# A change to a kernel

A Trainium2 kernel in raw Bass. Each change is traced through the code before it is run; then its result is given, and at the end why.

## The inputs

From the reference program:

~~~python
D_MODEL = 1024
BATCH = 1
SEQ = 512
DEPTH = 1
MEM_LEN = 256
HEAD_DIM = 64
ATTN_WIDTH = D_MODEL // 2
N_Q_HEADS = ATTN_WIDTH // HEAD_DIM
N_KV_HEADS = N_Q_HEADS // 4
Q_PER_KV = N_Q_HEADS // N_KV_HEADS
WINDOW = 128
BLOCK = 128
CONV_CH = D_MODEL // 4
CONV_WIDTH = 31
MEM_WIDTH = D_MODEL // 4
N_MEM_HEADS = MEM_WIDTH // HEAD_DIM
MIX_WIDTH = ATTN_WIDTH + CONV_CH + MEM_WIDTH
ROPE_THETA = 500000.0
ROPE_DIM = HEAD_DIM // 4
D_FF = 256 * math.ceil(8 * D_MODEL / 3 / 256)
EPS = 1e-6
Q_COLS = N_Q_HEADS * HEAD_DIM
KV_COLS = N_KV_HEADS * HEAD_DIM
GLU_COLS = 2 * CONV_CH
MQ_COLS = N_MEM_HEADS * HEAD_DIM
IN_COLS = Q_COLS + 2 * KV_COLS + GLU_COLS + MQ_COLS
SPLITS = [Q_COLS, Q_COLS + KV_COLS, Q_COLS + 2 * KV_COLS, Q_COLS + 2 * KV_COLS + GLU_COLS]
DEPTH_2 = 2
N_MIXERS = 2
N_HEADS = 16
N_KV_HEADS_2 = 4
GROUP = N_HEADS // N_KV_HEADS_2
IDX_HEADS = 8
IDX_DIM = 64
TOPK_MAX = 256
Q_BLOCK = 128
ROPE_THETA_2 = 10000.0
CONV_WIDTH_2 = 3
NORM_EPS = 1e-6
def setup_inputs(seed=0):
    out = dict(first_inputs(seed))
    for name, value in second_inputs(seed + 1).items():
        if name != "x":
            out[name + "_2"] = value
    return out
def setup_inputs(seed=0):
    import zlib
    import numpy as np
    out = dict(_drawn_inputs(seed))
    spreads = {}
    factors = {'g_q': 7.972,
     'g_k': 7.877,
     'sinks': 64.0,
     'b_dw': 3.859,
     'g_conv_ln': 2.918,
     'b_conv_ln': 8.0,
     'g_mem': 8.0,
     'g_mq': 8.0,
     'g_mk': 8.0,
     'norm1_g_2': 4.602,
     'norm2_g_2': 7.299,
     'attn_q_norm_g_2': 8.0,
     'attn_k_norm_g_2': 8.0,
     'idx_k_ln_g_2': 8.0,
     'idx_k_ln_b_2': 8.0}
    for name, (base, spread) in spreads.items():
        noise = np.random.default_rng([zlib.crc32(name.encode()), seed]).standard_normal(out[name].shape)
        drawn = base * np.exp(spread * noise) if base else spread * noise
        out[name] = __import__('jax').numpy.asarray(drawn.astype(out[name].dtype))
    for name, factor in factors.items():
        out[name] = (out[name] * factor).astype(out[name].dtype)
    return out
~~~

## The kernel

This version passes the check below. Parts that the changes do not touch are left out, as marked.

~~~python
from contextlib import ExitStack
import math
import numpy as np
import concourse.bass as bass
from concourse import mybir
ALU = mybir.AluOpType
ACT = mybir.ActivationFunctionType
F32 = mybir.dt.float32
F32R = mybir.dt.float32r
BF16 = mybir.dt.bfloat16
I32 = mybir.dt.int32
AX_X = mybir.AxisListType.X
P = 128
T = 512
D = 1024
KC = D // P
# ... lines 17 to 19 left out
TT = T // P
# ... lines 21 to 23 left out
RING = 4
LEAD = 3
WT = KC * P
DOWN_CUTS = (0, 6, 12, 17, 22)
UP_JOBS = 2 * FC
DOWN_JOBS = 4 * KC
# ... lines 30 to 49 stand in the diff
PAD_A = CONV_A - 1
PAD_B = CONV_B - 1
# ... lines 52 to 60 left out
PI_B = float(np.float32(np.round((TWO_PI - PI_A) * 2 ** 21) / 2 ** 21))
PI_C = float(np.float32(TWO_PI - PI_A - PI_B))
# ... lines 63 to 66 left out
for _name, _n in (("g_ffn1", KC), ("g_mix", KC), ("g_ffn2", KC), ("n1_0", KC), ("n2_0", KC), ("n1_1", KC),
                  ("n2_1", KC), ("g_mem", KC), ("g_q", 1), ("g_k", 1), ("g_mq", 1), ("g_mk", 1), ("g_q2", 1),
                  ("g_k2", 1), ("ln_g", 1), ("ln_b", 1), ("b_dw", 2), ("cln_g", 2), ("cln_b", 2), ("w_dw", 2 * CONV_A),
                  ("sinks", 8), ("conv_w", KC * CONV_B), ("ada_b", 2 * 6 * KC), ("freq_a", 1), ("freq_b", 1), ("sign_a", 1), ("sign_b", 1)):
# ... lines 71 to 80 left out
    def at(self, key):
        assert self.keys[self.given] == key, (key, self.keys[self.given])
        self.given += 1
        return self.sem
def build(nc, A, out):
    ctx = ExitStack()
    with ctx:
# ... lines 88 to 136 left out
        ones = keep("ones", P)
        cols = keep("cols", NCOLS)
        modc = keep("modc", 2 * 6 * KC)
# ... lines 140 to 155 left out
        c_over = over[:, :, KC - 1, :]
        c_apart = ada_raw[:, 2 * T:4 * T].rearrange("p (s t) -> p s t", s=2)
        c_room = nc.dram_tensor("c_room", (P, 2 * T), F32).ap().rearrange("p (s t) -> p s t", s=2)
        ada_tile = (ada_raw[:, 0:2 * T].rearrange("p (s t) -> p s t", s=2), over[:, :, KC - 2, :], over[:, :, KC - 3, :])
        tab_one, tab_two, tab_sin, tab_cos = (ada_raw[:, n * T:(n + 1) * T] for n in range(4))
        def bank(n):
            return ps[:, n * T:(n + 1) * T]
        def chunk(t, k, width=T):
            return t[:, k * width:(k + 1) * width]
        def col(name, n=0, count=1):
            at = COLS[name][0] + n
            return cols[:, at:at + count]
# ... lines 168 to 174 left out
        TILES_A = ["g0", "a0", "kA", "g1", "a1", "vA", "qA0", "qA1", "qA2", "qA3", "mq0", "mq1",
                   "mk0", "mk1", "mv0", "mv1"]
        TILES_B = ["ki", "wi", "qi0", "qi1", "qi2", "qi3", "vB0", "vB1", "kB0", "kB1"] + [f"qB{t}" for t in range(8)]
        first_job, at = {}, 0
        for stage, count in (("ffn0", UP_JOBS + DOWN_JOBS), ("mixA", len(TILES_A)), ("outA", KC),
                             ("ffn1", UP_JOBS + DOWN_JOBS), ("mixB", len(TILES_B)), ("outB", KC),
                             ("ffn2", UP_JOBS + DOWN_JOBS), ("mixC", 3 * KC), ("outC", KC),
                             ("ffn3", UP_JOBS + DOWN_JOBS)):
# ... lines 183 to 217 left out
        ada_done = sem("ada_done")
# ... lines 219 to 243 left out
        RAW = {n: first_job[stage] for n, stage in enumerate(("ffn0", "mixA", "ffn1", "mixB", "ffn2", "mixC", "ffn3"))}
        RAW_PAIRS = {n: 2 if n == 0 else 1 for n in RAW}
# ... lines 246 to 253 stand in the diff
            same = [q for q in range(r) if ADA_SLOTS[q] == ADA_SLOTS[r]]
            return same[-1] if same else None
        def raw_halves(n):
            return (raw2_hi, raw2_lo) if n == 4 else (h_hi, h_lo)
        def shift_of(n):
            return modc[:, 3 * (n - 3) * KC:(3 * (n - 3) + 1) * KC]
        def shift_sum(n, s):
            return tmp[:, 3 * T + s * P:3 * T + s * P + (8 if n == 3 and s == 1 else P)]
# ... lines 262 to 271 left out
        HEADS = [t for t in TILES_A + TILES_B if has_norm(t) or has_rope(t)]
# ... lines 273 to 275 left out
        def step_of_rope(t):
            if t == "ki":
                return 6
            at = (TILES_A if t in TILES_A else TILES_B).index(t)
            return at + 4 if t[0] == "k" else at + 2
# ... lines 281 to 287 stand in the diff
        sq_read = Marks(sem("sq_read"), SQUARES)
        h_scaled = Marks(sem("h_scaled"), SCALED)
# ... lines 290 to 297 left out
        h_roped = Marks(sem("h_roped"), ROPES)
# ... lines 299 to 323 left out
        evac = Marks(sem("evac"), [t for t in TILES_A + TILES_B if is_token_major(t) or t == "ki" or t[0] == "g"])
# ... lines 325 to 406 left out
        TOP_EARLY = sum(before + between for before, between in TOPS_AT.values())
        TAPS_AT = {2: 3, 3: 3, 4: 6, 5: 6, 6: 5, 7: 6, 8: 3, 9: 5, 10: 5, 11: 4, 12: 3}
        LATE_TAPS = 2 * CONV_A - sum(TAPS_AT.values())
# ... lines 410 to 416 left out
        TAB = ["ang", "turns", "whole", "r1p", "r1", "r2p", "r2", "r3p", "r3", "clamp"]
        d_conv = Marks(sem("d_conv"), [(t, c) for c in range(2) for t in range(CONV_A)])
# ... lines 419 to 426 stand in the diff
                        ("tabB", "sin"), ("tabB", "abs"), ("tabB", "cos"), "stdB"])
        shift_acc = Marks(sem("shift_acc"), [(n, q, k) for n in SHIFTED for q in range(2) for k in range(KC)])
        g_misc = Marks(sem("g_misc"), [("tabA", s) for s in ["pos"] + TAB] + ["mem_sq", "mem_sum4", "mem_sum2", "mem_sum"] +
                       [("tabB", s) for s in ["pos"] + TAB])
        p_misc = Marks(sem("p_misc"), ["mem_total", "mem_spread", "conv_total", "conv_var", "conv_spread", "shift3", "ki_total", "shift4", "shift5", "shift6"])
# ... lines 432 to 446 left out
        def after(eng, marks, key):
            eng.wait_ge(marks.sem, marks.value[key])
# ... lines 449 to 469 left out
        def half_of(n, name):
            slot = {"A11": 0, "A12": 0, "S3": 1, "S2": 2, "S4": 2, "S1": 3, "A22": 3}[name]
            at = ((first_job[f"ffn{n}"] + slot) % RING) * WT
            return at + (HW if name in ("A12", "S4", "A22") else 0)
        def raw_half(n, u, which):
            slot = (unit_job(n, u) + which // 2) % RING
# ... lines 476 to 511 left out
        def _(sp):
            def load(first, i, step, src):
                slot, width = first % RING, src.shape[-1]
                sp.wait_ge(w_lo_done, i * step + (first + 1))
                sp.dma_start(w_raw[:, slot * WT:slot * WT + width], src).then_inc(w_in[slot], 16)
# ... lines 517 to 550 left out
            def swap_halves(t):
# ... lines 552 to 564 left out
                for head in range(0, P, HD):
                    for to, of in ((head, head + half), (head + half, head)):
                        sp.dma_start(turned(t)[to:to + half, :], straight(t)[of:of + half, :]).then_inc(rot_sem(t)[0], 16)
# ... lines 568 to 593 left out
        def _(pool):
            def c_again(stage):
                pool.wait_ge(c_stored, 16)
                pool.wait_ge(ada_done, ADA_FIRST[stage])
                pool.dma_start(c_row(stage), c_room).then_inc(c_in, 16)
            def ada_load(r):
                slot = ADA_SLOTS[r]
                if ada_before(r) is not None:
                    pool.wait_ge(ada_done, ada_before(r) + 1)
                pool.dma_start(ada_tile[slot], A["ada_w"][r].rearrange("p (s t) -> p s t", s=2)).then_inc(ada_in[slot], 16)
            def ada_rows(n):
                stage = f"ffn{n}"
                pool.wait_ge(job_done, first_job[stage] + UP_JOBS + RING)
                if n == 0:
                    pool.dma_start(c_over, A["c_row"].rearrange("p (s t) -> p s t", s=2)).then_inc(c_in, 16)
                else:
                    c_again(stage)
                placed = False
                for r in range(ADA_FIRST[stage], ADA_FIRST[stage] + ADA_COUNT[stage]):
# ... lines 613 to 615 left out
                            after(pool, a_misc, (("tabA", "tabB")[n], "cos"))
                    ada_load(r)
# ... lines 618 to 628 stand in the diff
                pool.wait_ge(w_hi_done, first + 1)
                pool.wait_ge(w_lo_done, first + RING)
                for half in range(2):
                    at = slot * WT + half * WT // 2
# ... lines 633 to 635 left out
            def tables(which, positions, freq, turn):
                pool.wait_ge(hid_done, (turn - 1) * FC + 12)
                if turn == 2:
                    after(pool, h_roped, "qA3")
                    pool.wait_ge(ada_done, ADA_FIRST["ffn1"])
# ... lines 641 to 652 left out
                pool.tensor_scalar(tab_two, tab_one, 1.0 / TWO_PI, ROUNDER, ALU.mult, ALU.add).then_inc(did("turns"), 1)
# ... lines 654 to 662 left out
            tables("tabA", "positions", col("freq_a"), 1)
            ada_rows(0)
            for j in range(LEAD):
# ... lines 666 to 671 left out
            def halve_memory(part, done, before):
                after(pool, g_misc, before)
# ... lines 674 to 683 stand in the diff
                    pool.tensor_tensor(qA[:, :], memx[:, :], memx[:, :], ALU.mult).then_inc(g_misc.at("mem_sq"), 1)
                    halve_memory(4, "mem_sum4", "mem_sq")
# ... lines 686 to 688 left out
                if j == 11:
                    after(pool, a_misc, "mem_hi")
# ... lines 691 to 698 stand in the diff
                        after(pool, g_kept, group)
                        to, _ = group_places(True, group)
                        high, _ = group_places(False, group)
                        kept = kept_turned(group).rearrange("p (k t) -> p k t", k=2)
                        pool.tensor_tensor(to, kept, f32(high), ALU.subtract).then_inc(g_low.at(group), 1)
            after(pool, h_roped, "qA3")
            tables("tabB", "positions_2", col("freq_b"), 2)
            ada_rows(1)
            for j in range(LEAD):
                split(first_job["mixB"] + j)
            pool.wait_ge(x_done, 32)
# ... lines 710 to 720 stand in the diff
                    after(pool, i_sum, (1, 5))
                if j == 11:
                    after(pool, i_sum, (2, 1))
# ... lines 724 to 734 stand in the diff
                for n, ((s_hi, s_lo), (m_hi, m_lo)) in enumerate(pairs):
                    if ready:
# ... lines 737 to 739 left out
                    mm = pe.matmul(dest, s_lo, m_hi, start=False, stop=last and n == len(pairs) - 1)
# ... lines 741 to 748 left out
            def norm_total(n):
                pe.wait_ge(ss_done, (KC + 1) * (n + 1))
                for b in range(TT):
                    mm = pe.matmul(bank(6)[:, b:b + 1], ssum[:, b * P:(b + 1) * P], ones[:, 0:1], start=True, stop=True)
                mm.then_inc(total_done, 1)
            def idle(count):
                for _ in range(count):
                    pe.matmul(bank(7)[:, 0:P], ones[:, :], ones[:, :], start=True, stop=True)
            def norm_spread(n):
                if n == 0:
                    pe.wait_ge(identity_in, 16)
                pe.wait_ge(rstd_done, n + 1)
                for b in range(TT):
# ... lines 762 to 776 stand in the diff
                    for k in range(KC):
                        pe.wait_ge(raw_lo_done, n * KC + k + 1)
# ... lines 779 to 784 left out
                        if k < KC - 1 and last:
                            mm.then_inc(raw_read, 1)
                        if (pair, k) == TOTAL_AT.get(n):
# ... lines 788 to 793 stand in the diff
                hid_hi, hid_lo, _, t_hi, t_lo, _, _ = places(n)
                def up(i, first=False, normed_first=None):
# ... lines 796 to 813 left out
                def half_product(dest, name, moving_of, first, last):
# ... lines 815 to 1017 left out
            def pair_score(pair, q_of, k_of, ident, mask):
# ... lines 1019 to 1021 left out
                to = scores_of(pair, n)
# ... lines 1023 to 1047 left out
            def pair_values(pair, pT, width, values_of):
# ... lines 1049 to 1054 left out
                for half in range(2):
                    at = (2 * (X % 2) + half) * width
                    slot = 2 * (X % 2) + half
# ... lines 1058 to 1080 left out
            def betweenA(m, part):
# ... lines 1082 to 1087 left out
                if part == 0 and m == 6:
# ... lines 1089 to 1092 left out
                    mm.then_inc(p_misc.at("mem_total"), 1)
                if part == 1 and m == 7:
# ... lines 1095 to 1099 left out
                    mm.then_inc(p_misc.at("mem_spread"), 1)
# ... lines 1101 to 1103 left out
            def sumsA(u):
                if u == LATE_TAPS + 2:
# ... lines 1106 to 1108 left out
                    mm.then_inc(p_misc.at("conv_total"), 1)
                if u == LATE_TAPS + 9:
# ... lines 1111 to 1113 left out
                    mm.then_inc(p_misc.at("conv_var"), 1)
                if u == len(PAIRS_A) + 2:
# ... lines 1116 to 1121 left out
                    mm.then_inc(p_misc.at("conv_spread"), 1)
# ... lines 1123 to 1171 left out
            def betweenB(m, part):
# ... lines 1173 to 1176 left out
                if part == 0 and m == 3:
                    after(pe, evac, "ki")
                    pe.matmul(bank(6), matsB[:, P:2 * P], kraw[:, :], start=True, stop=True)\
                        .then_inc(p_misc.at("ki_total"), 1)
# ... lines 1181 to 1234 left out
        def _(act):
            def split(first, i, step, width=WT):
                slot = first % RING
                cut = slice(slot * WT, slot * WT + width)
                act.wait_ge(w_in[slot], i * (16 * step // RING) + 16 * (first // RING + 1))
# ... lines 1240 to 1283 left out
            def ffn(n, shift, next_gain=None):
# ... lines 1285 to 1346 left out
                def second_high_of(u, i, which):
                    act.wait_ge(w_sum_done, i * 8 + (4 * nth_unit(n, u) + W_SUM[("S4", "S1")[which]]))
                    act.wait_ge(job_done, i * 4 + (unit_job(n, u - 1) + 1 + which + RING))
                    at, slot = half_of(n, ("S2", "S1")[which]), (unit_job(n, u) + which) % RING
                    act.activation(w_hi[:, at:at + WT], w_raw[:, slot * WT:(slot + 1) * WT], ACT.Copy).then_inc(w_hi_done, 1)
# ... lines 1352 to 1388 left out
                def early_down(s):
                    job, m = J + UP_JOBS + s, nth_unit(n, FC - 1)
                    slot = job % RING
                    act.wait_ge(w_in[slot], 16 * (job // RING + 1))
# ... lines 1393 to 1420 left out
                def down(i, last, by_parts=False, first=False, ends=False):
                    for s in range(8):
# ... lines 1423 to 1426 left out
                        if first and s == 3 and n == 0:
                            act.wait_ge(c_in, 16)
                            act.activation(c_over, c_over, ACT.Silu).then_inc(c_ready, 1)
# ... lines 1430 to 1499 left out
            def query_std(which, count):
                mine = [QUERIES[which == "B"].index(t) for t in TURNED_SQUARES if t[1] == which]
                first, last = 2 * TT * mine[0], 2 * TT * (mine[-1] + 1)
# ... lines 1503 to 1533 left out
            def group_high(group):
                after(act, o_turned, group)
                to, of = group_places(False, group)
                act.activation(to, of, ACT.Copy).then_inc(g_hi.at(group), 1)
# ... lines 1538 to 1556 left out
            act.activation(sink8[:, :], col("sinks", 0, 8), ACT.Copy).then_inc(a_misc.at("sink8"), 1)
# ... lines 1558 to 1684 left out
            attention(PAIRS_B, pB, T, pTB, qscB, lambda u: None)
            after(act, d_misc, "geff1")
            project("outB", 4, geff[:, KC:2 * KC])
            ffn(2, modc[:, 3 * KC:4 * KC], geff[:, 2 * KC:3 * KC])
            norm(5, modc[:, 6 * KC:7 * KC])
            J = first_job["mixC"]
            for i in range(2):
                for q in range(12):
# ... lines 1693 to 1695 left out
                    if (i, q) == (0, 0):
                        after(act, d_misc, "c_scaled")
# ... lines 1698 to 1700 left out
                        act.wait_ge(z_done, i * 4 + (l + 1))
                        act.activation(chunk(c_sb, l % 2), bank(q % 4), ACT.Copy).then_inc(c_done, 1)
# ... lines 1703 to 1708 stand in the diff
        @block.vector
        def _(dve):
            def split(first, i=0, step=4, width=WT):
                slot = first % RING
                cut = slice(slot * WT, slot * WT + width)
                dve.wait_ge(w_hi_done, i * step + (first + 1))
                dve.tensor_tensor(w_lo[:, cut], w_raw[:, cut], f32(w_hi[:, cut]), ALU.subtract).then_inc(w_lo_done, 1)
            def lead(first, i=0, step=4):
                if first + LEAD < JOBS or step > 4:
                    split(first + LEAD, i, step)
            def sum_x(r, j, parity):
                dve.wait_ge(sq_done, j + (8 * r + 1))
                dve.wait_ge(ss_done, j + ((KC + 1) * r + 1))
                dve.tensor_tensor(ssum[:, :], ssum[:, :], chunk(tmp, parity), ALU.add).then_inc(ss_done, 1)
# ... lines 1723 to 1726 left out
            def update_x(r, j, b, gates, job, i, step):
                dve.wait_ge(job_done, i * step + (job + 1 + RING))
                here = x[:, bass.ds(j * T, T)]
                dve.scalar_tensor_tensor(here, bank(b), gates[:, bass.ds(j, 1)], here, ALU.mult, ALU.add)\
# ... lines 1731 to 1736 left out
            def shift_through(n, q):
                job, acc = RAW[n] + q, shift_sum(n, q)
                width, at = acc.shape[-1], (job % RING) * WT
                dve.wait_ge(w_hi_done, job + 1)
                for k in range(KC):
                    w = w_raw[:, at + k * width:at + (k + 1) * width]
                    if k == 0:
                        dve.tensor_scalar(acc, w, shift_of(n)[:, 0:1], None, ALU.mult).then_inc(shift_acc.at((n, q, k)), 1)
                    else:
                        after(dve, shift_acc, (n, q, k - 1))
                        dve.scalar_tensor_tensor(acc, w, shift_of(n)[:, k:k + 1], acc, ALU.mult, ALU.add)\
                            .then_inc(shift_acc.at((n, q, k)), 1)
            def norm(n, gain, shift):
# ... lines 1750 to 1767 left out
                for k in range(KC + 1):
# ... lines 1769 to 1777 left out
                    if k:
                        dve.wait_ge(h_hi_done, KC * n + k)
                        dve.scalar_tensor_tensor(chunk(h_lo, k - 1), fresh(n, k - 1, ring), shift[:, k - 1:k],
                                                 f32(chunk(h_hi, k - 1)), ALU.add, ALU.subtract)\
# ... lines 1782 to 1785 left out
                if n in SHIFTED:
                    after(dve, p_misc, f"shift{n}")
                    for s in range(2):
                        width = shift_sum(n, s).shape[-1]
                        copied = dve.tensor_copy(shift_out(n, s)[0:width, :],
                                                 bank(7)[0:width, 8 + 2 * (n - 3) + s:9 + 2 * (n - 3) + s])
                    copied.then_inc(d_misc.at(f"shift{n}"), 1)
                if n % 2 == 0 and n // 2 in SEVEN:
                    dve.tensor_tensor(shift_gap[:, :], shift[:, 0:KC // 2], shift[:, KC // 2:KC], ALU.subtract)\
# ... lines 1795 to 1801 stand in the diff
                at = ADA_FIRST[stage] + r
                slot = ADA_SLOTS[at]
                dve.wait_ge(ada_in[slot], 16 * (ada_used(at) + 1))
                if stage == "ffn0":
# ... lines 1806 to 1813 stand in the diff
                hid_hi, hid_lo, hid_whole, t_hi, t_lo, t_sum, h_whole = places(n)
                def hidden_low(i, u):
# ... lines 1816 to 1819 left out
                def up(i, first=False):
                    for s in range(4):
# ... lines 1822 to 1835 left out
                        elif raw:
# ... lines 1837 to 1844 left out
                            else:
                                after(dve, d_misc, f"shift{2 * n}")
                                dve.scalar_tensor_tensor(chunk(tmp, 2 + u), chunk(tmp, 2 + u), shift_out(2 * n, 1),
                                                         chunk(tmp, u), ALU.add, ALU.mult).then_inc(hid_done, 1)
# ... lines 1849 to 1856 left out
                def t_sums(k):
# ... lines 1858 to 1863 left out
                    dve.scalar_tensor_tensor(t_room(t_sum, k, 2), near[:, high], shift_gap[:, k:k + 1], far[:, high],
                                             ALU.add, ALU.subtract).then_inc(t_sum_done, 1)
                    dve.wait_ge(t_sum_done, first + 1)
                    dve.scalar_tensor_tensor(t_room(t_sum, k, 1), far[:, high], up_shift, t_room(t_sum, k, 0),
                                             ALU.add, ALU.subtract).then_inc(t_sum_done, 1)
                    dve.wait_ge(t_sum_done, first + 3)
                    dve.scalar_tensor_tensor(t_room(t_sum, k, 3), far[:, low], up_shift, t_room(t_sum, k, 1),
                                             ALU.add, ALU.subtract).then_inc(t_sum_done, 1)
# ... lines 1872 to 1875 left out
                def third_sum(u, i):
# ... lines 1877 to 1880 left out
                    dve.tensor_tensor(sum_room(n), raw_half(n, u, 0), raw_half(n, u, 2), ALU.add).then_inc(w_sum_done, 1)
                def first_sum(u, i):
                    dve.wait_ge(w_sum_done, i * 8 + (4 * nth_unit(n, u) + W_SUM["S3"]))
                    dve.tensor_tensor(raw_half(n, u, 2), raw_half(n, u, 2), raw_half(n, u, 3), ALU.add).then_inc(w_sum_done, 1)
                def second_sum(u, i):
                    dve.wait_ge(first_lo_done, i * 2 + (nth_unit(n, u) + 1))
                    dve.wait_ge(w_sum_done, i * 8 + (4 * nth_unit(n, u) + W_SUM["S1"]))
                    dve.tensor_tensor(raw_half(n, u, 0), raw_half(n, u, 0), raw_half(n, u, 2), ALU.add).then_inc(w_sum_done, 1)
                def fourth_sum(u, i):
                    dve.wait_ge(w_sum_done, i * 8 + (4 * nth_unit(n, u) + W_SUM["S2"]))
                    dve.tensor_tensor(raw_half(n, u, 1), raw_half(n, u, 1), raw_half(n, u, 0), ALU.add).then_inc(w_sum_done, 1)
                def first_low_of(u, i):
                    at, slot = half_of(n, "A11"), unit_job(n, u) % RING
# ... lines 1894 to 1901 left out
                def second_low_of(u, i, which):
                    at, slot = half_of(n, ("S2", "S1")[which]), (unit_job(n, u) + which) % RING
# ... lines 1904 to 1913 left out
                def raw_both():
# ... lines 1915 to 1918 left out
                    else:
                        after(dve, d_misc, f"shift{2 * n}")
                        dve.scalar_tensor_tensor(chunk(hid_whole, 0), chunk(tmp, 2), shift_out(2 * n, 1), chunk(tmp, 0),
                                                 ALU.add, ALU.mult).then_inc(hid_done, 1)
# ... lines 1923 to 1929 left out
                def unit(i, e, last=False):
# ... lines 1931 to 1945 left out
                    dve.tensor_tensor(unit_bank(u, "e"), kept_part(u, "S3"), kept_part(u, "S1"), ALU.add).then_inc(up_sum_done, 1)
# ... lines 1947 to 1952 left out
                    dve.tensor_tensor(both, both, gate_banks(u), ALU.add).then_inc(gate_sum_done, 1)
# ... lines 1954 to 1964 left out
                def units():
# ... lines 1966 to 1995 left out
                    unit(UNITS // 2 - 1, 1, last=True)
                def down(i, last, by_parts=False, rows=(0,) * 8):
                    for s in range(8):
                        for r in range(sum(rows[:s]), sum(rows[:s + 1])):
                            ada_row(f"ffn{n}", sum(map(sum, ADA_AT[f"ffn{n}"][:i])) + r)
                        if last and s == 6:
                            if n == 0:
                                gains(0, "n1_0", 1)
# ... lines 2004 to 2014 stand in the diff
                                whole_low(u)
                        if by_parts and s >= 6:
# ... lines 2017 to 2020 left out
                        if s % 4 == 3 and not by_parts:
                            t = s // 4
                            update_x(2 * n + 1, i * 2 + t, 4 + t, gates, J + UP_JOBS + s, i, 8)
                            if n < 3:
# ... lines 2025 to 2031 stand in the diff
                else:
                    up(0, True)
# ... lines 2034 to 2039 left out
                if n < 3:
                    clear_sum(2 * n + 1)
                    for i in range(KC // 2):
                        down(i, i == KC // 2 - 1, by_parts=i == 0 and n in SEVEN, rows=ADA_AT[f"ffn{n}"][i])
# ... lines 2044 to 2048 left out
            def project(stage, r, gates, next_gain):
                J = first_job[stage]
                clear_sum(r)
                for i in range(KC // 4):
                    for s in range(4):
                        if stage == "outC" or i * 4 + s + LEAD >= KC:
                            if i * 4 + s + LEAD == KC:
                                dve.wait_ge(w_lo_done, J + KC + RING)
                            if r >= 4 and i * 4 + s + LEAD in (KC, KC + 1):
# ... lines 2058 to 2071 stand in the diff
                lead(J + 3, KC // 4 - 1)
            def ones_beside(v, count):
# ... lines 2074 to 2081 left out
            def head_norm(t, dest):
                W = M if t[:2] == "mk" else T
                after(dve, h_spread, t)
                if t == "ki":
                    dve.scalar_tensor_tensor(dest, dest, col("ln_g"), bank(5), ALU.mult, ALU.mult)\
                        .then_inc(d_misc.at("ki_g"), 1)
                    after(dve, d_misc, "ki_g")
                    dve.tensor_scalar(dest, dest, col("ln_b"), None, ALU.add).then_inc(h_normed.at(t), 1)
# ... lines 2090 to 2092 left out
            def head_rope(t, rop, dest):
# ... lines 2094 to 2100 left out
                dve.tensor_tensor(dest, chunk(rop, 0), chunk(rop, 1), ALU.add).then_inc(h_roped.at(t), 1)
# ... lines 2102 to 2110 left out
            def pair_max(pair, qns):
                n, q = keys_of(pair), query_column(pair)
                top_, shift = small2(0, pair), small2(1, pair)
# ... lines 2114 to 2124 left out
                if pair[0] != "win":
                    dve.tensor_tensor(shift, top_, qns[:, q:q + 2], ALU.mult).then_inc(u_negmax.at(pair), 1)
# ... lines 2127 to 2132 left out
                dve.scalar_tensor_tensor(shift, sink, -1.0, top_, ALU.mult, ALU.min).then_inc(u_negmax.at(pair), 1)
# ... lines 2134 to 2136 left out
            def keep_turned(pair, pT, width):
                X = PAIRS.index(pair)
# ... lines 2139 to 2159 left out
            def group_low(group):
                after(dve, g_hi, group)
                to, of = group_places(True, group)
                high, _ = group_places(False, group)
                dve.tensor_tensor(to, of, f32(high), ALU.subtract).then_inc(g_lo.at(group), 1)
# ... lines 2165 to 2173 left out
            dve.memset(ones[:, :], 1.0).then_inc(job_done, RING)
# ... lines 2175 to 2205 left out
            def conv_tap(t, c):
                src = glu[:, c * (PAD_A + T) + t:c * (PAD_A + T) + t + T]
                w = col("w_dw", c * CONV_A + t)
                if t == 0:
                    after(dve, glu_done, f"a{c}")
                    dve.tensor_scalar(bank(2 + c), src, w, col("b_dw", c), ALU.mult, ALU.add).then_inc(d_conv.at((t, c)), 1)
                else:
                    after(dve, d_conv, (t - 1, c))
                    dve.scalar_tensor_tensor(chunk(conv, c) if t >= LEAVES_BANK[c] else bank(2 + c), src, w,
                                             chunk(conv, c) if t > LEAVES_BANK[c] else bank(2 + c),
                                             ALU.mult, ALU.add).then_inc(d_conv.at((t, c)), 1)
# ... lines 2217 to 2259 left out
            def conv_part(u):
                if 1 <= u <= LATE_TAPS:
                    conv_tap(CONV_A - LATE_TAPS - 1 + u, 1)
                if u in (LATE_TAPS + 4, LATE_TAPS + 5):
                    after(dve, p_misc, "conv_total")
                    for c in [u - LATE_TAPS - 4]:
                        dve.scalar_tensor_tensor(chunk(conv, c), bank(5), -1.0 / (2 * P), chunk(conv, c), ALU.mult,
                                                 ALU.add).then_inc(d_misc.at(f"ctr{c}"), 1)
                if u == LATE_TAPS + 7:
                    after(dve, a_misc, "conv_sq1")
                    dve.tensor_tensor(chunk(hsA, 0), chunk(hsA, 0), chunk(hsA, 1), ALU.add).then_inc(d_misc.at("conv_sqs"), 1)
                if u == 26:
                    after(dve, a_misc, "conv_std")
                    dve.reciprocal(hrA[:, 64 + 32:64 + 32 + TT], hrA[:, 32:32 + TT]).then_inc(d_misc.at("conv_rstd"), 1)
# ... lines 2274 to 2290 left out
            dve.tensor_tensor(kraw[:, :], bank(0), ssum[:, :], ALU.mult).then_inc(d_misc.at("ki_scaled"), 1)
            dve.tensor_tensor(relu[0:8, 0:T], bank(1)[0:8, :], ssum[0:8, :], ALU.mult).then_inc(d_misc.at("wi_scaled"), 1)
            def index_sum(b, h):
# ... lines 2294 to 2301 left out
                else:
                    after(dve, i_sum, (b, h - 1))
                    dve.scalar_tensor_tensor(s, r, w, s, ALU.mult, ALU.add).then_inc(i_sum.at((b, h)), 1)
# ... lines 2305 to 2320 left out
            ones_beside(vB, 4 * TT).then_inc(d_misc.at("onesB"), 1)
            narrow("B", matsB, ident16B, mask16B)
            done = 0
            for m in range(2, len(TILES_B) + 1):
                if m == 2:
                    after(dve, p_misc, "ki_total")
                    dve.scalar_tensor_tensor(kraw[:, :], bank(6), -1.0 / HD, kraw[:, :], ALU.mult, ALU.add)\
                        .then_inc(d_misc.at("ki_ctr"), 1)
# ... lines 2329 to 2347 left out
            def topB(u):
                if u == 1:
                    head_rope("qB7", ropB, chunk(qB, 7))
                at = TOP_EARLY + sum(n for v, n in TOPS_IN_PAIRS.items() if v < u)
                for b, r in ROUND_LIST[at:at + TOPS_IN_PAIRS.get(u, 0)]:
                    take_top(b, r)
            query_inverse("B", 8 * len(QUERIES[1]), qscB, qnsB)
            attention(PAIRS_B, qnsB, pTB, T, osbB, topB)
            after(dve, d_misc, "geff1")
            project("outB", 4, modc[:, 2 * KC:3 * KC], geff[:, KC:2 * KC])
            ffn(2, geff[:, KC:2 * KC], modc[:, 3 * KC:4 * KC], modc[:, 5 * KC:6 * KC], geff[:, 2 * KC:3 * KC])
            norm(5, geff[:, 2 * KC:3 * KC], modc[:, 6 * KC:7 * KC])
            for l in range(2):
                dve.memset(zc[:, l * (PAD_B + T):l * (PAD_B + T) + PAD_B], 0.0)
            J = first_job["mixC"]
            for i in range(2):
# ... lines 2364 to 2369 stand in the diff
                        dve.tensor_tensor(zc[:, PAD_B:PAD_B + T], bank(1), ssum[:, :], ALU.mult)\
                            .then_inc(d_misc.at("z_scaled"), 1)
# ... lines 2372 to 2374 left out
                    if role == 1:
# ... lines 2376 to 2379 left out
                        if (i, q) == (0, 1):
                            after(dve, d_misc, "z_scaled")
                            dve.scalar_tensor_tensor(z, z, shift_out(5, 1), chunk(c_sb, 0), ALU.add, ALU.mult).then_inc(z_done, 1)
# ... lines 2383 to 2385 left out
                        for t in range(CONV_B):
# ... lines 2387 to 2391 left out
                            else:
                                dve.wait_ge(tap_done, i * 12 + (3 * l + t + 4))
                                dve.scalar_tensor_tensor(y, z, w, y, ALU.mult, ALU.add).then_inc(tap_done, 1)
# ... lines 2395 to 2431 left out
def layout(v):
# ... lines 2433 to 2461 left out
    q, k, vv, u, mq = np.split(w, [512, 640, 768, 1280], axis=1)
# ... lines 2463 to 2465 left out
    w = np.concatenate([ug[:, :P], ua[:, :P], k, ug[:, P:], ua[:, P:], vv, q, mq, g["w_mem_kv"][0]], axis=1)
    a["w_mix"] = tiles(w)
    w = g["w_out"][0]
    a["w_out"] = tiles(np.concatenate([heads_apart(w[:512], 0, order), w[512:]], axis=0))
    w = g["attn_w_in_2"][0]
    q, k, vv, qi, ki, wi = np.split(w, [1024, 1280, 1536, 2048, 2112], axis=1)
    order = [h for pair in range(2) for r in range(4) for h in (8 * pair + r, 8 * pair + 4 + r)]
    q = heads_apart(q, 1, order)
    main = tiles(np.concatenate([ki, ki, qi, vv, k, q], axis=1))
    wt = np.zeros((1, P, WT), np.float32)
    wt[:, :, :KC * 8] = tiles(wi, 8)
    a["w_mix_b"] = np.concatenate([main[0:1], wt, main[1:]], axis=0)
    a["w_out_b"] = tiles(heads_apart(g["attn_w_out_2"][0], 0, order))
    b_gate, c_gate, uu = (tiles(t) for t in np.split(g["conv_w_in_2"][0], 3, axis=1))
# ... lines 2480 to 2486 stand in the diff
    import concourse.bacc as bacc
    from concourse.bass_utils import run_bass_kernel_spmd
    arrays = layout(inputs)
    nc = bacc.Bacc("TRN2", target_bir_lowering=False, num_devices=1)
    aps = {n: nc.dram_tensor(f"in_{n}", a.shape, mybir.dt.from_np(a.dtype), kind="ExternalInput").ap()
# ... lines 2492 to 2496 left out
    return np.ascontiguousarray(got.reshape(D, T).T).reshape(1, T, D)
~~~

## The check

Each version is built for the chip and then run in the instruction-level simulator with its race detector on. The run must end, and the outputs must be finite and agree with the reference within bounds. A version can fail by a data race, a semaphore race, a deadlock, NaN or inf, wrong values, a read of memory that it has not written, or a refusal by the build. The simulator fills memory that was never written with NaN and refuses most reads of bytes that still belong to an earlier tile.

## Change 1, to the kernel above

~~~diff
--- before.py
+++ after.py
@@ -30,20 +30,20 @@
 ADA_ROWS = 2 * 6 * KC
 ADA_AT = {
     "ffn0": ((0, 0, 0, 0, 1, 1, 1, 1), (1, 2, 1, 1, 2, 1, 2, 1), (1, 2, 1, 1, 2, 1, 2, 1), (1, 1, 1, 1, 0, 0, 0, 0)),
-    "outA": ((1, 1, 1, 1, 1, 1, 1, 1),),
-    "ffn1": ((0, 0, 0, 0, 1, 1, 1, 1), (1, 1, 1, 1, 1, 1, 1, 1), (1, 1, 1, 1, 1, 1, 1, 1), (1, 1, 0, 0, 0, 0, 0, 0)),
-    "outB": ((1, 1, 1, 1, 1, 0, 0, 0),),
+    "ffn1": ((0, 0, 0, 0, 1, 1, 1, 1), (1, 1, 1, 1, 1, 2, 1, 1), (1, 1, 1, 1, 1, 2, 1, 1), (1, 1, 0, 0, 0, 0, 0, 0)),
     "ffn2": ((0, 0, 0, 0, 1, 1, 1, 1), (1, 2, 1, 1, 1, 2, 1, 1), (1, 2, 1, 1, 1, 2, 1, 1), (1, 1, 0, 0, 0, 0, 0, 0)),
-    "outC": ((1, 1, 1, 1, 1, 0, 0, 0),),
+    "mixC": ((1, 0, 1) * 5 + (1, 0, 1, 1, 0, 1, 1, 0, 0),),
 }
 ADA_STAGES = list(ADA_AT)
 ADA_COUNT = {stage: sum(map(sum, at)) for stage, at in ADA_AT.items()}
 ADA_FIRST = {stage: sum(ADA_COUNT[t] for t in ADA_STAGES[:n]) for n, stage in enumerate(ADA_STAGES)}
 def ada_slots(stage):
-    if stage[:3] == "out":
+    if stage == "mixC":
         return (0,) * ADA_COUNT[stage]
     late = sum(ADA_AT[stage][3])
     return ((1, 2, 0) * 32)[:ADA_COUNT[stage] - late] + (1, 0, 1, 0)[:late]
+ADA_GROUPS = (0, 1, 4, 7, 2, 3, 5, 6, 8, 10, 9, 11)
+ADA_ORDER = [g * KC + k for g in ADA_GROUPS for k in range(KC)]
 ADA_SLOTS = sum((ada_slots(stage) for stage in ADA_STAGES), ())
 CONV_A = 31
 CONV_B = 3
@@ -246,8 +246,9 @@
         TOTAL_AT = {n: (0, 1) if n else (0, KC - 2) for n in RAW}
         SPREAD_AT = {n: (0, 2) if n else (1, 0) for n in RAW}
         SHIFTED = range(3, 7)
+        LEADS = (2,)
         def c_row(stage):
-            return c_apart if stage[:3] == "out" else c_over
+            return c_apart if stage == "mixC" else c_over
         def ada_used(r):
             return ADA_SLOTS[:r].count(ADA_SLOTS[r])
         def ada_before(r):
@@ -281,7 +282,6 @@
         def ropes_at(tiles, m):
             due = [t for t in tiles if has_rope(t) and step_of_rope(t) == m]
             return sorted(due, key=lambda t: t[0] != "k")
-        ROPES_A = [t for m in range(len(TILES_A) + 4) for t in ropes_at(TILES_A, m)]
         ROPES = [t for tiles in (TILES_A, TILES_B) for m in range(len(tiles) + 4) for t in ropes_at(tiles, m)]
         RINGED = [t for t in HEADS if has_rope(t) and t[0] == "q"]
         h_sq = Marks(sem("h_sq"), SQUARES)
@@ -419,8 +419,8 @@
         d_misc = Marks(sem("d_misc"),
                        ["geff0", "g0_scaled", "a0_scaled", "onesA", "ident16A", "mask16A", "mem_rstd"] +
                        [("mem", k) for k in range(KC)] +
-                       ["qinvA", "qscA", "qnsA", "ctr0", "ctr1", "conv_sqs", "conv_rstd", "conv_n0", "conv_n1", "geff1", "shift3", "ki_scaled", "wi_scaled", "onesB", "ident16B", "mask16B", "ki_ctr", "ki_g",
-                        "qinvB", "qscB", "qnsB", "geff2", "shift4", "geff3", "shift5", "c_scaled", "z_scaled", "shift6"])
+                       ["qinvA", "qscA", "qnsA", "ctr0", "ctr1", "conv_sqs", "conv_rstd", "conv_n0", "conv_n1", "geff1", "geff2", "shift3", "ki_scaled", "wi_scaled", "onesB", "ident16B", "mask16B", "ki_ctr", "ki_g",
+                        "qinvB", "qscB", "qnsB", "shift4", "geff3", "shift5", "c_scaled", "z_scaled", "shift6"])
         a_misc = Marks(sem("a_misc"),
                        ["sink8", ("tabA", "sin"), ("tabA", "abs"), ("tabA", "cos"), "mem_std", "mem_hi", "stdA",
                         "conv_sq0", "conv_sq1", "conv_std", "conv_y0", "conv_y1",
@@ -618,11 +618,6 @@
                     if n == 0 and r == 2:
                         pool.wait_ge(c_ready, 1)
                         pool.dma_start(c_room, c_over).then_inc(c_stored, 16)
-            def ada_beside(stage, tile):
-                if tile == 0:
-                    c_again(stage)
-                if tile < ADA_COUNT[stage]:
-                    ada_load(ADA_FIRST[stage] + tile)
             pool.wait_ge(raw_lo_done, KC)
             def split(first):
                 slot = first % RING
@@ -674,10 +669,6 @@
                 pool.tensor_tensor(qA[:, 0:part * M], qA[:, 0:part * M], qA[:, part * M:2 * part * M], ALU.add)\
                     .then_inc(g_misc.at(done), 1)
             for j in range(LEAD, len(TILES_A) + KC):
-                if j == len(TILES_A):
-                    after(pool, h_roped, ROPES_A[-1])
-                if j - len(TILES_A) - LEAD + 1 >= 0:
-                    ada_beside("outA", j - len(TILES_A) - LEAD + 1)
                 split(first_job["mixA"] + j)
                 if j == 5:
                     pool.wait_ge(stage_in, 32)
@@ -691,8 +682,6 @@
                     for k in range(4):
                         low = pool.tensor_tensor(chunk(mh_lo, k), chunk(memx, k), f32(chunk(mh_hi, k)), ALU.subtract)
                     low.then_inc(mem_low, 1)
-            for tile in range(KC - LEAD + 1, KC):
-                ada_beside("outA", tile)
             def turned_lows():
                 for group in GROUPS:
                     if low_by_pool(group):
@@ -710,11 +699,7 @@
             pool.dma_start(matsB[:, :], A["mats"]).then_inc(stage_in, 16)
             for j in range(LEAD, len(TILES_B) + KC):
                 if j == len(TILES_B) + LEAD:
-                    after(pool, h_roped, "qB7")
-                    ada_beside("outB", 0)
                     turned_lows()
-                if j - len(TILES_B) - LEAD + 1 > 0:
-                    ada_beside("outB", j - len(TILES_B) - LEAD + 1)
                 if j == 9:
                     after(pool, h_roped, "qi3")
                 if j == 10:
@@ -724,11 +709,11 @@
                 if 15 <= j <= 20:
                     after(pool, h_roped, f"qB{j - 15}")
                 split(first_job["mixB"] + j)
-            for tile in range(KC - LEAD + 1, KC):
-                ada_beside("outB", tile)
+            after(pool, h_roped, "qB7")
             ada_rows(2)
-            for tile in range(KC):
-                ada_beside("outC", tile)
+            c_again("mixC")
+            for r in range(ADA_COUNT["mixC"]):
+                ada_load(ADA_FIRST["mixC"] + r)
         @block.tensor
         def _(pe):
             def product(ready, dest, pairs, first, last):
@@ -762,15 +747,15 @@
                     mm = pe.matmul(bank(6)[:, b * P:(b + 1) * P], token_rstd[:, b:b + 1].to_broadcast([P, P]), identity[:, :],
                                    start=True, stop=True)
                 mm.then_inc(spread_done, 1)
+            def shift_total(n):
+                after(pe, shift_acc, (n, 1, KC - 1))
+                for s in range(2):
+                    acc = shift_sum(n, s)
+                    mm = pe.matmul(bank(7)[0:acc.shape[-1], 8 + 2 * (n - 3) + s:9 + 2 * (n - 3) + s], acc, ones[:, 0:1],
+                                   start=True, stop=True)
+                mm.then_inc(p_misc.at(f"shift{n}"), 1)
             def first_two(js, n, pairs=1):
                 hi, lo = raw_halves(n)
-                if n in SHIFTED:
-                    after(pe, shift_acc, (n, 1, KC - 1))
-                    for s in range(2):
-                        acc = shift_sum(n, s)
-                        mm = pe.matmul(bank(7)[0:acc.shape[-1], 8 + 2 * (n - 3) + s:9 + 2 * (n - 3) + s], acc, ones[:, 0:1],
-                                       start=True, stop=True)
-                    mm.then_inc(p_misc.at(f"shift{n}"), 1)
                 for pair in range(pairs):
                     last = pair == pairs - 1
                     take(js + 2 * pair + 1)
@@ -788,6 +773,8 @@
                             norm_total(n)
                         if (pair, k) == SPREAD_AT.get(n):
                             norm_spread(n)
+                        if n in SHIFTED and (pair, k) == (0, KC - 2):
+                            shift_total(n)
             def ffn(n):
                 J = first_job[f"ffn{n}"]
                 N = 2 * n
@@ -1703,6 +1690,7 @@
                     if role == 2:
                         act.wait_ge(y_done, i * 4 + (l + 3))
                         act.activation(y_hi[:, bass.ds(i * (4 * T) + l * T, T)], chunk(tap, l % 2), ACT.Copy).then_inc(y_hi_done, 1)
+            act.wait_ge(ada_done, ADA_ROWS)
             after(act, d_misc, "geff3")
             project("outC", 6, geff[:, 3 * KC:4 * KC])
             ffn(3, modc[:, 9 * KC:10 * KC])
@@ -1795,7 +1783,7 @@
                         .then_inc(shift_gap_done, 1)
                     dve.wait_ge(shift_gap_done, SEVEN.index(n // 2) + 1)
             def gains(n, g, scale_at):
-                dve.wait_ge(ada_done, (scale_at + 1) * KC)
+                dve.wait_ge(ada_done, (ADA_GROUPS.index(scale_at) + 1) * KC)
                 dve.scalar_tensor_tensor(geff[:, n * KC:(n + 1) * KC], modc[:, scale_at * KC:(scale_at + 1) * KC], 1.0,
                                          col(g, 0, KC), ALU.add, ALU.mult).then_inc(d_misc.at(f"geff{n}"), 1)
             def ada_row(stage, r):
@@ -1806,8 +1794,9 @@
                     dve.wait_ge(c_ready, 1)
                 else:
                     dve.wait_ge(c_in, 16 * (ADA_STAGES.index(stage) + 1))
-                dve.tensor_tensor_reduce(ada_tile[slot], ada_tile[slot], c_row(stage), 1.0, col("ada_b", at), ALU.mult, ALU.add,
-                                         modc[:, at:at + 1]).then_inc(ada_done, 1)
+                to = ADA_ORDER[at]
+                dve.tensor_tensor_reduce(ada_tile[slot], ada_tile[slot], c_row(stage), 1.0, col("ada_b", to), ALU.mult, ALU.add,
+                                         modc[:, to:to + 1]).then_inc(ada_done, 1)
             def ffn(n, gain, shift, gates, next_gain=None):
                 norm(2 * n, gain, shift)
                 J = first_job[f"ffn{n}"]
@@ -2004,11 +1993,12 @@
                                 dve.wait_ge(c_stored, 16)
                             elif n == 1:
                                 gains(1, "n2_0", 4)
+                                gains(2, "n1_1", 7)
                             elif n == 2:
                                 gains(3, "n2_1", 10)
                         if last and n in (1, 2) and 8 - LEAD <= s < 10 - LEAD:
                             shift_through(2 * n + 1, s - (8 - LEAD))
-                        if not (last and (n != 2 and s >= 8 - LEAD or s == 7)):
+                        if not (last and (n not in LEADS and s >= 8 - LEAD or s == 7)):
                             split(J + UP_JOBS + s + LEAD, i, 8, down_width(s, by_parts, last))
                         if by_parts and s < 4:
                             for u in range(6 + 4 * s, 10 + 4 * s):
@@ -2025,7 +2015,7 @@
                                 sum_x(2 * n + 1, i * 2 + t, t)
                             if next_gain is not None:
                                 raw_low(2 * n + 1, i * 2 + t, next_gain)
-                        if last and n == 2 and s == 7:
+                        if last and n in LEADS and s == 7:
                             split(J + UP_JOBS + s + LEAD, i, 8)
                 if n in SEVEN:
                     units()
@@ -2058,14 +2048,10 @@
                                 shift_through(r, i * 4 + s + LEAD - KC)
                             if i * 4 + s < KC - 1:
                                 lead(J + s, i)
-                        for q in range(ADA_AT[stage][0][i * 4 + s]):
-                            ada_row(stage, sum(ADA_AT[stage][0][:i * 4 + s]) + q)
-                        if stage == "outB" and i * 4 + s == 6:
-                            gains(2, "n1_1", 7)
                         if stage == "outB" and i * 4 + s == 0:
-                            dve.wait_ge(ada_done, 3 * KC)
+                            dve.wait_ge(ada_done, 5 * KC)
                         if stage == "outC" and i * 4 + s == 0:
-                            dve.wait_ge(ada_done, 9 * KC)
+                            dve.wait_ge(ada_done, ADA_ROWS)
                         update_x(r, i * 4 + s, s, gates, J + s, i, 4)
                         sum_x(r, i * 4 + s, s % 2)
                         raw_low(r, i * 4 + s, next_gain)
@@ -2364,6 +2350,9 @@
                 for q in range(12):
                     if i or q:
                         lead(J + q, i, 12)
+                    tile = 12 * i + q
+                    for r in range(sum(ADA_AT["mixC"][0][:tile]), sum(ADA_AT["mixC"][0][:tile + 1])):
+                        ada_row("mixC", r)
                     if (i, q) == (0, 0):
                         dve.wait_ge(job_done, J + 2 + RING)
                         dve.tensor_tensor(chunk(c_sb, 0), bank(0), ssum[:, :], ALU.mult).then_inc(d_misc.at("c_scaled"), 1)
@@ -2480,7 +2469,7 @@
     a["w_mix_c"] = np.ascontiguousarray(np.stack([c_gate, uu, b_gate], axis=1)).reshape(3 * KC, P, WT)
     a["w_out_c"] = tiles(g["conv_w_out_2"][0])
     ada = [np.asarray(g["ada_w_2"][l]).T for l in range(2)]
-    a["ada_w"] = np.ascontiguousarray(np.concatenate(ada, axis=0)).reshape(ADA_ROWS, P, D)
+    a["ada_w"] = np.ascontiguousarray(np.concatenate(ada, axis=0).reshape(ADA_ROWS, P, D)[ADA_ORDER])
     a["c_row"] = np.ascontiguousarray(np.broadcast_to(g["c_2"].reshape(1, D), (P, D)))
     return a
 def kernel(**inputs):
~~~

### Trace

1. The hunks, in order.
 - Constants: `ADA_AT` loses "outA" and "outB", gains rows in "ffn1", and replaces "outC" with a 24-entry "mixC". `ADA_GROUPS` and `ADA_ORDER` permute the modulation rows.
 - `LEADS = (2,)`; `c_row` returns `c_apart` for "mixC".
 - `ROPES_A` is removed. "geff2" moves earlier in `d_misc`.
 - Pool: `ada_beside` and its calls are removed, the `h_roped` "qB7" wait moves, and mixC loads follow `ada_rows(2)`.
 - PE: `shift_total` moves from before the pairs to `(0, KC - 2)` (tmp chunk 3, bank 7 columns 8 to 15).
 - ACT: a new `act.wait_ge(ada_done, ADA_ROWS)` before `project("outC", ...)`.
 - DVE: `gains` thresholds, the `ada_row` destination, `gains(2, ...)` in ffn1, project waits, and `ada_row("mixC", r)` in the mixC loop.
 - Layout: `ada_w` is permuted.

2. Threshold constants. D is 1024, so KC = 8 and `ADA_ROWS = 2 * 6 * KC` = 96. Both new full waits, on ACT and on DVE (`outC`), ask `ada_done` for 96.

3. Rows in the version that passes:
 - ffn0: 4 + 11 + 11 + 4 = 30.
 - outA 8; ffn1: 4 + 8 + 8 + 2 = 22; outB 5.
 - ffn2: 4 + 10 + 10 + 2 = 26; outC 5.
 The sum is 30 + 8 + 22 + 5 + 26 + 5 = 96, equal to the constant.

4. Rows after the change.
 - ffn0 is unchanged at 30.
 - ffn1: (0,0,0,0,1,1,1,1) is 4, (1,1,1,1,1,2,1,1) is 9, another 9, then 2, giving 24. Running total 54.
 - ffn2 is 26. Running total 80.
 - mixC: `(1, 0, 1) * 5` is 15 entries with sum 10. `(1, 0, 1, 1, 0, 1, 1, 0, 0)` is 9 entries; its thirds sum to 2, 2 and 1, so 5. That makes 24 entries with sum 15.
 The total is 95, one short of 96. The length matches `tile = 12 * i + q`, 0 to 23, so the loop drops no entry of its own.

5. Can the missing row come from elsewhere? `ada_done` is incremented in the printed code only by `dve.tensor_tensor_reduce(...).then_inc(ada_done, 1)` in `ada_row`. It is called from `down` for the ffn stages and from the mixC loop. `project` no longer calls it. Trips in mixC:
 - tile 0: sum of the empty prefix 0 to 1, row r = 0, at = 80.
 - tile 12: the prefix of 12 entries sums to 8, so r = 8, at = 88.
 - tile 21: the prefix of 21 is 10 + 4 = 14, so r = 14, at = 94.
 - tiles 22 and 23: none.
 The last index is 94 and `ada_done` ends at 95. `ADA_ORDER[95]` is group 11, k = 7, so column 95 of `modc` is never computed. Pool likewise loads only `range(ADA_COUNT["mixC"])` = 15 rows.

6. Does the wait precede anything that could raise the count? DVE issues `project("outC", ...)` after its mixC loop, and there `dve.wait_ge(ada_done, ADA_ROWS)` sits before `update_x` of tile 0. All of DVE's `ada_row` calls lie before it, so DVE waits on a count only DVE raises, stopped at 95. ACT stops at its own wait before `project("outC", ...)`. Neither can proceed on any schedule, and the outC product never reaches `x`.

7. Earlier thresholds: is there a hang or a premature read before that point?
 - `gains(0, "n1_0", 1)`: group 1 is at index 1, threshold 16, with 30 done by the end of ffn0.
 - `gains(1, ..., 4)` needs 24 and `gains(2, ..., 7)` needs 32; the count at ffn1's end is 54.
 - outB's gates are group 2, index 4, and the wait is 40, already met. Group 3, used as a shift, is index 5, 48 rows, inside 54.
 - `gains(3, ..., 10)`: index 9, threshold 80, exactly the count after ffn2's last rows at s = 1; the call is at s = 6.
 - Group 6 (index 7) ends at 64 and group 8 at 72, both inside 80.
 These all meet their counts.

8. `c_in`: four stages each load the row once, so mixC waits for 16 * 4 = 64 and receives it from `c_again("mixC")`. That waits `ada_done` >= `ADA_FIRST["mixC"]` = 80, which is met. Every mixC tile is slot 0, `ada_raw[:, 0:2T]`, disjoint from `c_apart` at 2T:4T. Each load waits for the previous use through `ada_before`, so the loads advance to row 94.

9. `d_misc` order: DVE issues geff1 then geff2 in ffn1's last pass, ahead of norm 3's "shift3". The new list has the same order, so `at`'s assertion holds.

10. `ADA_ORDER` is a permutation of 96: the groups name 0 to 11 once each. The bias and destination use the same `to`, and the layout indexes with the same list, so loaded rows match their columns.

11. Moved `shift_total`: does DVE overwrite tmp chunk 3, or does something else write bank 7, before PE is done? It still follows `after(pe, shift_acc, (n, 1, KC - 1))`, and DVE's copy waits on `p_misc` shift{n}. But it now comes after `norm_spread`, so DVE's norm loop can run beside it. What that loop writes through `ring`, and where `idle` is called, lie in left-out lines; the printed lines show no conflict.

12. Removed Pool waits: `after(pool, h_roped, ROPES_A[-1])` guarded the removed loads, and `after(pool, h_roped, "qA3")` still precedes `tables("tabB", ...)`. `turned_lows` loses the "qB7" wait in front of it, but waits `g_kept` for each group. `ada_rows(2)` still has "qB7" ahead of it.

13. Weighing. The row count of 95 against a wait for 96 is certain on every schedule, and it stops ACT and DVE at the start of outC. The moved shift sum is only a possibility resting on left-out lines. No assertion on the count appears among the printed lines, so the build is not shown to refuse it. The forecast is a run that stops with ACT and DVE waiting for ever on `ada_done`.

Verdict before the run: it deadlocks (chance of passing: 3 in 100).

### Result

The version deadlocked.

~~~text
DeadlockException: Deadlock detected!
simulate(): machine quiescent with 41 timeline(s) still parked — deadlock:
  core 0 I-10393: parked on SemWait { wait: SyncWait { sync_type: semaphore, id: 142, ant_name: Some("ada_done"), wait_mode: sem_ge_imm, wait_value: Some(96), wait_reg: None }, receive_overhead_ns: 4 }
  core 0 I-14063: parked on SemWait { wait: SyncWait { sync_type: semaphore, id: 114, ant_name: Some("w_hi_done"), wait_mode: sem_ge_imm, wait_value: Some(306), wait_reg: None }, receive_overhead_ns: 7 }
  core 0 I-14619: parked on SemWait { wait: SyncWait { sync_type: semaphore, id: 96, ant_name: Some("barrier_Pool_Activation_PE_DVE_SP_gather"), wait_mode: sem_ge_imm, wait_value: Some(4), wait_reg: None }, receive_overhead_ns: 8 }
  core 0 I-14654: parked on SemWait { wait: SyncWait { sync_type: semaphore, id: 115, ant_name: Some("w_lo_done"), wait_mode: sem_ge_reg, wait_value: None, wait_reg: Some("SP_tmp_655") }, receive_overhead_ns: 0 }
  core 0 I-6985: parked on SemWait { wait: SyncWait { sync_type: semaphore, id: 115, ant_name: Some("w_lo_done"), wait_mode: sem_ge_reg, wait_value: None, wait_reg: Some("PE_tmp_6982") }, receive_overhead_ns: 29 }
[cut]
~~~

## Trying a fix

Steps 4 to 6 found it: the parked wait for `ada_done` at 96 asks for `ADA_ROWS`, while `ADA_AT` yields 95. The parked `w_hi_done` and `w_lo_done` waits likely follow from it. "mixC" must supply row 95; ffn2 already ends at the 80 that `gains(3, ...)` needs.

~~~diff
--- before.py
+++ after.py
@@ -33,5 +33,5 @@
     "ffn1": ((0, 0, 0, 0, 1, 1, 1, 1), (1, 1, 1, 1, 1, 2, 1, 1), (1, 1, 1, 1, 1, 2, 1, 1), (1, 1, 0, 0, 0, 0, 0, 0)),
     "ffn2": ((0, 0, 0, 0, 1, 1, 1, 1), (1, 2, 1, 1, 1, 2, 1, 1), (1, 2, 1, 1, 1, 2, 1, 1), (1, 1, 0, 0, 0, 0, 0, 0)),
-    "mixC": ((1, 0, 1) * 5 + (1, 0, 1, 1, 0, 1, 1, 0, 0),),
+    "mixC": ((1, 0, 1) * 8,),
 }
 ADA_STAGES = list(ADA_AT)
~~~

Eight groups of two give 16 rows over 24 entries, so 80 + 16 = 96. Pool loads row 95 after row 94 is consumed, and DVE takes it at tile 23, before the outC waits. Earlier thresholds stay as they were. The remaining risk is what the stop hid: outC and ffn3, above all the moved shift sum for n = 6. The run reached outC, so the same shape at n = 4 raised no complaint, which outweighs that risk. Chance of passing: 90 in 100.

The patched version passed the check.

The run confirms that sixteen "mixC" rows complete the count and that outC and ffn3 then finish with agreeing values, though the patched version was not run on a chip. The patch cures the fault by computing the last `modc` column, and undoes no line of the change beyond one 0. It does not prove the moved `shift_total` or the dropped Pool waits one by one. An extra 1 at another zero entry of "mixC" gives the same total.

## Why change 1 failed

A wait for more than the sum of all increments never ends. Before the change the table held 30 + 8 + 22 + 5 + 26 + 5 = 96 rows, and DVE's printed `ada_done` wait in outC was only `9 * KC`. A chip would hang too: the Trainium skill's page on debugging hangs lists unsatisfiable semaphore waits as a cause (not run).

The trace in hindsight. Steps 4 and 5 decided it: 95 rows against a wait for 96, with `ada_row` as the only printed source. Recounted, those sums and the tile indices hold.

Step 6 is false in "DVE waits on a count only DVE raises, stopped at 95", and step 13 in "ACT and DVE waiting for ever on `ada_done`". In `project`, `lead(J + s, i)` precedes DVE's `ada_done` wait, and its `split` needs `w_hi_done` 306, which the stopped ACT does not supply. The message shows one wait on 306, likely DVE's. In this run it is therefore likely ACT's wait that closes the hang; DVE's own wait for 96 comes later and is not reached.

Step 11 rested on left-out lines. The patched version keeps the moved `shift_total` and passes, so the simulator found no conflict there.

To carry over. When a hand-written schedule table is reshaped and a wait for its full total is added, sum every row of the table and compare it with the constant waited for. To say which engine parks where, read each engine's earlier waits first, those inside the helpers that it calls included.
